# A change to a kernel

A Trainium2 kernel in raw Bass. Each change is traced through the code before it is run; then its result is given, and at the end why.

## The inputs

From the reference program:

~~~python
D_MODEL = 1024
BATCH = 1
SEQ = 256
DEPTH = 2
CHUNK = 64
Q_BLOCK = 128
NORM_EPS = 1e-6
N_MIXERS = 2
N_GDN_LAYERS = (DEPTH + 1) // 2
N_MLA_LAYERS = DEPTH // 2
GDN_K_HEADS = D_MODEL // 128
GDN_V_HEADS = 2 * GDN_K_HEADS
GDN_HEAD_K = 128
GDN_HEAD_V = 128
GDN_CONV = 4
GDN_KEY_DIM = GDN_K_HEADS * GDN_HEAD_K
GDN_VAL_DIM = GDN_V_HEADS * GDN_HEAD_V
GDN_CONV_DIM = 2 * GDN_KEY_DIM + GDN_VAL_DIM
GDN_IN_DIM = GDN_CONV_DIM + GDN_VAL_DIM + 2 * GDN_V_HEADS
MLA_HEADS = D_MODEL // 128
MLA_Q_RANK = 3 * D_MODEL // 8
MLA_KV_RANK = D_MODEL // 4
MLA_NOPE = 128
MLA_ROPE = 64
MLA_V = 128
MLA_IN_DIM = MLA_Q_RANK + MLA_KV_RANK + MLA_ROPE
ROPE_BASE = 10000.0
D_FF = -(-8 * D_MODEL // (3 * 256)) * 256
HEAD_DIM = 64
ROPE_THETA = 10000.0
BLOCK = 128
NEG_INF = -1e30
DA_HEADS = D_MODEL // (2 * HEAD_DIM)
DA_QK = DA_HEADS * 2 * HEAD_DIM
DA_V = DA_HEADS * 2 * HEAD_DIM
WINDOW = 128
SW_HEADS = D_MODEL // HEAD_DIM
SW_KV_HEADS = 4
SW_GROUP = SW_HEADS // SW_KV_HEADS
def setup_inputs(seed=0):
    out = dict(first_inputs(seed))
    for name, value in second_inputs(seed + 1).items():
        if name != "x":
            out[name + "_2"] = value
    return out
def setup_inputs(seed=0):
    import zlib
    import numpy as np
    out = dict(_drawn_inputs(seed))
    spreads = {}
    factors = {'gdn_out_norm': 2.866,
     'mla_q_norm': 8.0,
     'mla_kv_norm': 6.503,
     'ffn_norm_2': 3.323,
     'da_q_norm_2': 5.159,
     'da_k_norm_2': 5.117,
     'da_subln_2': 3.762,
     'kv_norm_2': 8.0,
     'k_norm_2': 8.0,
     'sw_q_norm_2': 8.0,
     'sw_sinks_2': 24.132}
    for name, (base, spread) in spreads.items():
        noise = np.random.default_rng([zlib.crc32(name.encode()), seed]).standard_normal(out[name].shape)
        drawn = base * np.exp(spread * noise) if base else spread * noise
        out[name] = __import__('jax').numpy.asarray(drawn.astype(out[name].dtype))
    for name, factor in factors.items():
        out[name] = (out[name] * factor).astype(out[name].dtype)
    return out
~~~

## The kernel

This version passes the check below. Parts that the changes do not touch are left out, as marked.

~~~python
from contextlib import ExitStack
import math
import concourse.bass as bass
from concourse import mybir
# ... lines 5 to 10 stand in the diff
P = 128
SEQ = 256
T = SEQ // P
D = 1024
# ... lines 15 to 17 left out
HALF = 512
# ... lines 19 to 24 left out
TAPS = 4
GH = 4
GROUPS = VH // GH
GA = GH // 2
# ... lines 29 to 31 left out
LH, NOPE, ROPE = 8, 128, 64
QR, KVR = 384, 256
LAT = QR + KVR + ROPE
HD = 64
DA_HEADS, SW_HEADS, SW_KV = 8, 16, 4
# ... lines 37 to 63 left out
class Signals:
    def __init__(self, sem):
# ... lines 66 to 77 left out
        self.dve_step = sem("dve_step")
# ... lines 79 to 108 left out
        self.sums = sem("sums")
# ... lines 110 to 113 left out
        self.ffn_act = sem("ffn_act")
        self.conv_done = sem("conv_done")
# ... lines 116 to 121 stand in the diff
        self.ba_abs = sem("ba_abs")
        self.ba_act = sem("ba_act")
# ... lines 124 to 156 left out
        self.o_psum = sem("o_psum")
# ... lines 158 to 172 left out
        self.v_ready = sem("v_ready")
        self.qr_ready = sem("qr_ready")
        self.da_copied = sem("da_copied")
# ... lines 176 to 182 left out
        self.sw_copied = sem("sw_copied")
# ... lines 184 to 186 left out
class Projection:
    def __init__(self, first, nk):
        self.first, self.nk, self.pieces = first, nk, nk
class FeedForward:
    def __init__(self, f, gu, down):
        self.f, self.gu, self.down = f, gu, down
class Transposes:
    def __init__(self, fills, banks, base, splits):
# ... lines 195 to 204 stand in the diff
        self.pT_psum = sem(f"{name}_pT_psum")
        self.pT = sem(f"{name}_pT")
        self.o_psum = sem(f"{name}_o_psum")
        self.end = sem(f"{name}_end")
class Chain:
    def __init__(self, eng, sem):
        self.eng, self.sem, self.n, self.turn = eng, sem, 0, 0
# ... lines 212 to 215 left out
    def wait(self):
        self.eng.wait_ge(self.sem, self.turn + self.n)
    def begin(self, i, per):
        self.start, self.per = self.n, per
        self.turn = i * per
    def end(self, times):
        assert self.n - self.start == self.per, (self.n - self.start, self.per)
        self.n = self.start + times * self.per
        self.turn = 0
def program(nc, a, out):
    with ExitStack() as ctx:
        def sb(name, cols, dt=F32, rows=P):
            return ctx.enter_context(nc.sbuf_tensor(name, [rows, cols], dt))
# ... lines 229 to 235 stand in the diff
        w_low = [sb(f"w_low{i}", SLOT, F32R) for i in range(SPLIT)]
        hT = sb("hT", 2 * KC * SEQ, F32R)[:, :].rearrange("p (a k n) -> p a k n", a=2, k=KC)
        with ExitStack() as under:
            arena = under.enter_context(nc.sbuf_tensor("arena", [P, 12288], F32))
        parts = sb("parts", 12288, F32R)
        work = sb("work", 11648)
        consts = sb("consts", N_CONST)
        gains = sb("gains", N_GAINS)
        convw = sb("convw", P)
# ... lines 245 to 250 stand in the diff
            return vectors[:, at:at + n]
        gfin, lam_row, alog, dtb, sinks = (vector(n) for n in ("final_norm", "da_lambda_2", "gdn_a_log", "gdn_dt_bias", "sw_sinks_2"))
        def view(region, at, *shape):
            n = 1
            for d in shape:
                n *= d
            flat = region[:, at:at + n]
            names = "abcd"[:len(shape)]
            if len(shape) == 1:
                return flat
            return flat.rearrange(f"p ({' '.join(names)}) -> p {' '.join(names)}",
                                  **{c: d for c, d in zip(names[1:], shape[1:])})
        def const(name):
            at, cols = CONST[name]
            return consts[:, at:at + cols]
        ident, ones = const("ident"), const("ones")
# ... lines 267 to 270 left out
        def cell(cols):
            at = cells[0]
            cells[0] += cols
            assert cells[0] <= 1024
            return small[:, at:at + cols]
        hn = view(arena, 8192, T, D)
        ssq, inv, rstd = cell(T), cell(T), cell(T)
        ssq_y, rs, rs_x, rs_y = cell(T), cell(T), cell(T), cell(T)
# ... lines 279 to 372 left out
        oss, oss_root = ([cell(T * GH) for _ in range(2)] for _ in range(2))
        l_cat = view(arena, 0, T, LAT)
        l_kr2 = view(arena, 1408, T, 2, ROPE)
        l_krT = view(arena, 1664, SEQ)
# ... lines 377 to 408 stand in the diff
        warm = cell(8)
        seed = cell(32)
        posf = cell(4)
        rotary = view(work, 11264, 3, 2 * T, 32)
# ... lines 413 to 442 left out
        def piece_slot(slots, n):
            k, cols, _ = pieces[n]
# ... lines 445 to 451 left out
        def quads(flat):
            return flat.rearrange("p (k n) -> p k n", k=4)
# ... lines 454 to 477 left out
        def add_transposes(fills, banks):
            base = sum(len(c.fills) for c in calls)
            split = len(fills[0][1][0][0].shape) == 3
            call = Transposes(fills, banks, base, sum(len(c.fills) for c in calls if c.splits >= 0) if split else -1)
            calls.append(call)
            return call
        def emptied(eng, g):
            eng.wait_ge(s.tp_a if g % 2 else s.tp_v, g // 2 + 1)
        def transposed(eng, call):
            end = call.base + len(call.fills) - 1
            emptied(eng, end)
            if end:
                emptied(eng, end - 1)
# ... lines 491 to 501 left out
        def empty_banks(eng, call, odd):
            for n, (_, outs) in enumerate(call.fills):
                g = call.base + n
                bank = B[call.banks[n % len(call.banks)]]
                if call.splits >= 0:
                    if odd:
                        eng.wait_ge(s.tp_psum, g + 1)
                        for dst, col, n_cols, by in outs:
                            last = nc.scalar.activation(dst[:, 0, :], bank[:, col:col + n_cols], ACT.Copy,
                                                        scale=1.0 if by is None else by)
# ... lines 512 to 523 left out
                for dst, col, n_cols, by in outs:
                    src = bank[:, col:col + n_cols]
# ... lines 526 to 530 left out
        def pair_fills(source, dst, tiles, by=None):
            fills = []
            for f in range(0, tiles, 2):
                ins = [(source(t, f + q), q * SEQ + t * P) for q in range(2) for t in range(T)]
                to = (dst[:, :, f:f + 2, :].rearrange("p a f n -> p a (f n)") if len(dst.shape) == 4
                      else dst[:, f:f + 2, :].rearrange("p f n -> p (f n)"))
                fills.append((ins, [(to, 0, HALF, by)]))
            return fills
        def norm_fills(k):
            name, row = NORM_GAINS[k]
            fills = []
            for b in range(KC // 2):
                ins = [(hn[:, t, (2 * b + q) * P:(2 * b + q + 1) * P], q * SEQ + t * P) for q in range(2) for t in range(T)]
                outs = [(hT[:, :, 2 * b + q, :], q * SEQ, SEQ, gain(name, row + 2 * b + q)) for q in range(2)]
                fills.append((ins, outs))
            return fills
# ... lines 547 to 566 stand in the diff
        def scale_outputs(tt, t):
            at = at_o[:, t, :].rearrange("p (g n) -> p g n", n=128)
            return tt(at, at, chunk_stat(0, 8)[:, t, :].unsqueeze(2).to_broadcast([P, 8, 128]), ALU.mult)
# ... lines 570 to 576 left out
        def rotate_chunk(own, tt, src, dst, pairs=halves_of, table=1):
# ... lines 578 to 588 left out
        def _(sp):
# ... lines 590 to 604 left out
        def _(pe):
            mm = nc.tensor.matmul
# ... lines 607 to 656 left out
            def turned(v):
                return lambda b, n, t: v[:, b, n, t * P:(t + 1) * P]
# ... lines 659 to 853 left out
            def ffn(F, k, after=None):
                at = F.f * GU * T
                def bank(c, t):
# ... lines 857 to 891 left out
                def hidden_in(n):
                    if n == 2:
                        turn_hidden(GU - 1)
                    if n % 2 == 0:
# ... lines 896 to 935 stand in the diff
            nc.tensor.transpose(B[1][:, 0:P], work[:, P:2 * P], ident).then_inc(s.table_psum, 1)
# ... lines 937 to 951 left out
            mm(B[4][:, T * VH:T * VH + VH], ones, gl[:, 0, :], start=True, stop=True).then_inc(s.gcum_psum, 1)
# ... lines 953 to 1022 left out
            fill_banks(pe, tp_qr)
# ... lines 1024 to 1034 stand in the diff
            ffn(ffns[1], 3, 5)
            by_tokens(a_da, HALF, lambda t: B[t], k=5)
            for c in range(1, 6):
                by_tokens(a_da + 4 * c, HALF, lambda t: B[(2 * c + t) % 8],
                          lambda t: c >= 4 and pe.wait_ge(s.da_copied, 2 * c + t - 7))
            pe.wait_ge(s.da_copied, 12)
# ... lines 1041 to 1049 stand in the diff
            transposed(pe, tp_do)
            projection(a_dout, turned(at_oT), 6)
            ffn(ffns[2], 6, 7)
            by_tokens(a_swq, HALF, lambda t: B[t], k=7)
            by_tokens(a_swq + 4, HALF, lambda t: B[2 + t])
            pe.wait_ge(s.kv_lo, 4)
            by_tokens(a_kv, HALF, lambda t: B[t], lambda t: pe.wait_ge(s.sw_copied, t + 1), src=hT2)
            pe.wait_ge(s.sw_copied, 6)
# ... lines 1058 to 1067 stand in the diff
            ffn(ffns[3], 8)
        @block.scalar
        def _(act):
            f = nc.scalar.activation
            own = Chain(act, s.act_step)
            def norm0():
                f(warm[:, 0:1], seed[:, 8:9], ACT.Sqrt)
                for t in range(T):
                    act.wait_ge(s.x_loaded, 16)
                    f(hn[:, t, :], x[:, t, :], ACT.Square, accum_out=ssq[:, t:t + 1]).then_inc(s.sq_done, 1)
# ... lines 1078 to 1081 left out
                    f(hn[:, t, 0:cols], x[:, t, 0:cols], ACT.Copy, scale=rstd[:, t:t + 1]).then_inc(s.hn_a, 1)
                empty_banks(act, tp_norm0, 1)
            def turned_high(k, t):
                for h in range(2):
                    act.wait_ge(s.xg_ready, 4 * TURN[k] + 2 * t + h + 1)
                    f(turned_tiles(hT, 0, t, h), quads(xg[:, t, h, :]), ACT.Copy).then_inc(s.h_hi, 1)
# ... lines 1088 to 1095 left out
            def projection(pr, k, done=0):
                end = pr.first + pr.pieces
# ... lines 1098 to 1107 left out
            def ffn(F, k, after=None):
                at = F.f * GU * T
                def gate(c):
                    for t in range(T):
# ... lines 1112 to 1115 left out
                        f(sg[:, c % 2, t, :], B[2 * (c % 2) + t][:, 0:256], ACT.Silu, scale=rs[:, t:t + 1]).then_inc(s.ffn_sg, 1)
                def high(c):
                    for t in range(T):
                        act.wait_ge(s.ffn_tp, at + 2 * c + t + 1)
                        f(aT[:, 0, 2 * c:2 * c + 2, t * P:(t + 1) * P], pairs(B[2 * (c % 2) + t][:, 0:256]),
                          ACT.Copy).then_inc(s.ffn_hi, 1)
                for c in range(GU + 1):
# ... lines 1123 to 1130 left out
                        high(c - 1)
                    if c < GU:
# ... lines 1133 to 1157 stand in the diff
            for n in range(SPLIT):
                split_high(act, n)
# ... lines 1160 to 1171 left out
            def tap(i):
# ... lines 1173 to 1175 left out
                f(cv[:, i % 4, :], B[6 + i % 2][:, 0:SEQ], ACT.Copy,
                  scale=cw[:, TAPS - 1, channel(i):channel(i) + 1]).then_inc(s.tap_done, 1)
# ... lines 1178 to 1193 left out
            def gate_diff(g):
                act.wait_ge(s.gb_psum, g + 1)
                for t in range(T):
                    for h in range(GH):
                        n = g * GH + h
                        last = f(g_d[:, t, h, :], B[(4 if g else 0) + t][:, h * P:(h + 1) * P], ACT.Relu, scale=-1.0,
                                 bias=gcum[:, t, n:n + 1])
# ... lines 1201 to 1369 left out
            for n in range(24):
# ... lines 1371 to 1378 left out
                used(act, a_da + n)
                banks = [B[(2 * c + t) % 8] for t in range(T)]
# ... lines 1381 to 1390 stand in the diff
            empty_banks(act, tp_do, 1)
            projection(a_dout, 6)
            ffn(ffns[2], 6, 7)
            for t in range(T):
                for h in range(2):
                    act.wait_ge(s.xkv_ready, 2 * t + h + 1)
                    f(turned_tiles(hT2, 0, t, h), quads(xg[:, t, h, :]), ACT.Copy).then_inc(s.kv_hi, 1)
            for n in range(12):
# ... lines 1399 to 1407 left out
                banks = [B[(2 * c + t) % 4] for t in range(T)]
                squared(c, lambda t: banks[t], 256 if c == 2 else HALF, 5)
                for t in range(T):
# ... lines 1411 to 1422 stand in the diff
        @block.vector
        def _(dve):
            v = nc.vector
            own = Chain(dve, s.dve_step)
            ts, tt, stt = v.tensor_scalar, v.tensor_tensor, v.scalar_tensor_tensor
            def norm0():
                for t in range(T):
# ... lines 1430 to 1432 left out
                    v.reciprocal(inv[:, t:t + 1], inv[:, t:t + 1]).then_inc(s.inv_done, 1)
                dve.wait_ge(s.rstd_done, 2)
                ts(hn[:, 1, HALF:D], x[:, 1, HALF:D], rstd[:, 1:2], None, ALU.mult).then_inc(s.hn_v, 1)
                empty_banks(dve, tp_norm0, 0)
            def residual(pr, t, done):
                if t == 0:
                    dve.wait_ge(s.sums, PROJECTIONS.index(pr.first) + 1)
# ... lines 1440 to 1495 left out
            def projection(pr, k, done=0):
                end = pr.first + pr.pieces
# ... lines 1498 to 1513 left out
            def ffn(F, k, after=None):
                at = F.f * GU * T
                def product(c):
                    for t in range(T):
                        dve.wait_ge(s.ffn_sg, at + 2 * c + t + 1)
                        g = sg[:, c % 2, t, :]
                        stt(g, B[2 * (c % 2) + t][:, 256:512], rs[:, t:t + 1], g, ALU.mult, ALU.mult).then_inc(s.ffn_prod, 1)
                def low(c):
                    for t in range(T):
                        dve.wait_ge(s.ffn_hi, at + 2 * c + t + 1)
                        hi, lo = (aT[:, b, 2 * c:2 * c + 2, t * P:(t + 1) * P] for b in range(2))
                        tt(lo, pairs(B[2 * (c % 2) + t][:, 0:256]), hi.bitcast(F32), ALU.subtract).then_inc(s.ffn_act, 1)
                for c in range(GU + 1):
# ... lines 1527 to 1532 left out
                        low(c - 1)
                    if c < GU:
# ... lines 1535 to 1573 stand in the diff
                own(ts(chunk_stat(c, n), chunk_stat(c, n), 1.0 / d, EPS, ALU.mult, ALU.add))
                own.wait()
                v.reciprocal(chunk_stat(c, n), chunk_stat(c, n)).then_inc(s.hss_inv, 1)
# ... lines 1577 to 1579 left out
            def rotate(x1, x2, o1, o2, table, t, n):
# ... lines 1581 to 1586 left out
                own(tt(o1, m[0], m[1], ALU.subtract))
                own(tt(o2, m[2], m[3], ALU.add))
                own.wait()
# ... lines 1590 to 1599 stand in the diff
            own(v.tensor_copy(gains[:, :], B[0][:, 0:N_GAINS]))
            own.wait()
            sub = gain("da_subln_2", 0)
            ts(sub, sub, 1.0 - LAMBDA_INIT, None, ALU.mult).then_inc(s.table_ready, 1)
# ... lines 1604 to 1607 left out
            def conv(i):
                n = channel(i)
                bank, c = B[6 + i % 2], cv[:, i % 4, :]
# ... lines 1611 to 1622 left out
            def scales(g):
                u = g % 2
                sums, y = kq_ssq[u], kq_root[u]
# ... lines 1626 to 1770 left out
            for g in range(GROUPS):
# ... lines 1772 to 1804 left out
                dve.wait_ge(s.o_psum, g * 2 + 1)
                rq = [per_head(q_inv[g % 2][:, t * GA:(t + 1) * GA], 2 * GD) for t in range(T)]
                tt(pairs(gd_o[g][:, 0, :]), pairs(B[2][:, :]), rq[0], ALU.mult)
                dve.wait_ge(s.o_psum, g * 2 + 2)
# ... lines 1809 to 1817 left out
            for n in range(6):
                split_low(dve, a_gout.first + n + SPLIT)
# ... lines 1820 to 1825 stand in the diff
            dve.wait_ge(s.lat_copied, 4)
            for t in range(T):
                kr = l_cat[:, t, QR + KVR:LAT].rearrange("p (n two) -> p two n", two=2)
# ... lines 1829 to 1835 left out
            v.reciprocal(lss, lss).then_inc(s.lss_inv, 1)
# ... lines 1837 to 1845 left out
            for n in range(6):
                split_low(dve, a_qup + n + SPLIT)
# ... lines 1848 to 1868 stand in the diff
                if n % 4 == 3 and c < 4:
                    dve.wait_ge(s.da_copied, 2 * c + 2)
                    lengths(c, qk_sq[:, c % 2, :, :], 8, HD)
# ... lines 1872 to 1888 stand in the diff
            own.wait()
            own(ts(chunk_stat(0, 8), chunk_stat(0, 8), 1.0 / 128, EPS, ALU.mult, ALU.add))
            own.wait()
            v.reciprocal(chunk_stat(0, 8), chunk_stat(0, 8)).then_inc(s.hss_inv, 1)
# ... lines 1893 to 1901 left out
            for t in range(T):
                for h in range(2):
                    tt(quads(xg[:, t, h, :]), quads(B[4 + 2 * t + h][:, :]), kv_gain(h), ALU.mult).then_inc(s.xkv_ready, 1)
            for t in range(T):
                for h in range(2):
# ... lines 1907 to 1912 stand in the diff
                if n % 4 == 3:
                    dve.wait_ge(s.sw_copied, 2 * c + 2)
# ... lines 1915 to 1924 left out
            dve.wait_ge(s.qk_roped, 6)
            own(rotate_chunk(own, tt, w_k, w_k2[:, :, :, 0, :]))
# ... lines 1927 to 1940 stand in the diff
        @block.gpsimd
        def _(pool):
            gp = nc.gpsimd
            own = Chain(pool, s.pool_step)
            ts, tt, copy = gp.tensor_scalar, gp.tensor_tensor, gp.tensor_copy
# ... lines 1946 to 1965 left out
            own(ts(m1, m1, -ROUND, -2 * math.pi, ALU.add, ALU.mult))
            own.wait()
            own(tt(turn_, turn_, m1, ALU.add))
# ... lines 1969 to 1986 stand in the diff
                    wide = gain_.shape[1]
                    at = groups(chunks[c], wide)
                    own(tt(at, at, gain_.unsqueeze(1).unsqueeze(1).to_broadcast([P, T, HALF // wide, wide]), ALU.mult))
                    own.wait()
                    at = groups(chunks[c])
# ... lines 1992 to 2006 stand in the diff
def constants():
# ... lines 2008 to 2011 left out
        at, cols = CONST[name]
# ... lines 2013 to 2050 left out
~~~

## The check

Each version is built for the chip and then run in the instruction-level simulator with its race detector on. The run must end, and the outputs must be finite and agree with the reference within bounds. A version can fail by a data race, a semaphore race, a deadlock, NaN or inf, wrong values, a read of memory that it has not written, or a refusal by the build. The simulator fills memory that was never written with NaN and refuses most reads of bytes that still belong to an earlier tile.

## Change 1, to the kernel above

~~~diff
--- before.py
+++ after.py
@@ -5,6 +5,7 @@
 F32 = mybir.dt.float32
 F32R = mybir.dt.float32r
 I32 = mybir.dt.int32
+BF16 = mybir.dt.bfloat16
 ALU = mybir.AluOpType
 ACT = mybir.ActivationFunctionType
 AX_X = mybir.AxisListType.X
@@ -116,6 +117,7 @@
         self.silu_done = sem("silu_done")
         self.tap_done = sem("tap_done")
         self.z_silu = sem("z_silu")
+        self.shades_ready = sem("shades_ready")
         self.mask_psum = sem("mask_psum")
         self.mask_ready = sem("mask_ready")
         self.ba_copied = sem("ba_copied")
@@ -195,10 +197,8 @@
         self.fills, self.banks, self.base = fills, banks, base
         self.splits = splits
 class Rounds:
-    def __init__(self, sem, name, rounds, scale, mask, dv, steps):
-        self.rounds, self.scale, self.mask, self.dv = rounds, scale, mask, dv
-        self.steps = steps
-        self.staged = sem(f"{name}_staged")
+    def __init__(self, sem, name, rounds, scale, masks, dv):
+        self.rounds, self.scale, self.masks, self.dv = rounds, scale, masks, dv
         self.scores = sem(f"{name}_scores")
         self.max = sem(f"{name}_max")
         self.exps = sem(f"{name}_exps")
@@ -229,7 +229,8 @@
         def sem(name):
             return ctx.enter_context(nc.semaphore(name))
         s = Signals(sem)
-        B = [ctx.enter_context(nc.psum_tensor(f"bank{i}", [P, HALF], F32)) for i in range(8)]
+        psum = ctx.enter_context(nc.psum_tensor("psum", [P, 8 * HALF], F32))
+        B = [psum[:, i * HALF:(i + 1) * HALF] for i in range(8)]
         ring = [sb(f"ring{i}", SLOT) for i in range(RING)]
         x = sb("x", T * D)[:, :].rearrange("p (t d) -> p t d", t=T)
         w_high = [sb(f"w_high{i}", SLOT, F32R) for i in range(SPLIT)]
@@ -245,6 +246,8 @@
         vectors = sb("vectors", N_VECTORS)
         small = sb("small", 1024)
         posi = sb("posi", 4, I32)
+        shades = sb("shades", 4 * P, BF16)
+        ident_b, shade_mla, shade_causal, shade_window = (shades[:, n * P:(n + 1) * P] for n in range(4))
         rope = sb("rope", 2 * 2 * T * 32)[:, :].rearrange("p (b f t n) -> p b f t n", b=2, f=2, t=T)
         def vector(name):
             at, n = VECTOR_AT[name]
@@ -377,32 +380,32 @@
         l_qr = view(arena, 1920, T, LH, ROPE)
         l_qnT = view(arena, 2944, LH, SEQ)
         l_knT = view(arena, 4992, LH, SEQ)
-        l_v = view(arena, 7040, T, LH * 128)
-        l_cqT = view(parts, 9088, 2, QR // P, SEQ)
-        l_ckvT = view(parts, 10624, 2, KVR // P, SEQ)
+        l_v = view(arena, 7040, T, LH, 129)
+        l_cqT = view(parts, 9104, 2, QR // P, SEQ)
+        l_ckvT = view(parts, 10640, 2, KVR // P, SEQ)
         l_squares = view(work, 2048, T, QR + KVR)
         l_qrT = view(work, 7936, LH // 2, SEQ)
         lss = cell(2 * T)
         at_o = view(work, 0, T, D)
         at_oT = view(parts, 0, 2, 8, SEQ)
-        at_q = view(work, 4096, 2, 2, SEQ)
-        at_qr = view(work, 5120, 2, SEQ)
-        at_k = at_qr
         at_s = view(work, 5632, 2, 2, 3 * P)
         at_pT = view(work, 7168, 2, 3 * P)
-        nmax, esum, esink, erecs = ([cell(4) for _ in range(2)] for _ in range(4))
+        at_maps = view(work, 4096, T, 2, P)
+        nmax, esum, erecs = ([cell(4).rearrange("p (t j) -> p t j", t=T) for _ in range(2)] for _ in range(3))
+        esink = [cell(4).rearrange("p (t j) -> p t j", t=T) for _ in range(4)]
         scratch = view(work, 6400, 4096)
         qk_sq = view(work, 6400, 2, T, HALF)
         rot = view(work, 8448, 4, T, HALF // 2)
-        d_qkv = view(arena, 0, T, 3072)
-        d_qT = view(arena, 6144, 8, SEQ)
-        d_kT = view(arena, 8192, 8, SEQ)
-        w_q = view(arena, 8192, T, D)
+        d_qk = view(arena, 0, T, 2048)
+        d_v = view(arena, 4096, T, DA_HEADS, 129)
+        d_qT = view(arena, 6160, 8, SEQ)
+        d_kT = view(arena, 8208, 8, SEQ)
         w_k = view(arena, 4096, T, SW_KV, HD)
-        w_v = view(arena, 4608, T, SW_KV * HD)
-        w_k2 = view(arena, 5120, T, SW_KV, 2, HD)
-        w_qT = view(arena, 6144, 8, SEQ)
-        w_kT = view(arena, 10240, SW_KV, SEQ)
+        w_v = view(arena, 4608, T, SW_KV, HD + 1)
+        w_k2 = view(arena, 5128, T, SW_KV, 2, HD)
+        w_qT = view(arena, 6152, 8, SEQ)
+        w_q = view(arena, 8200, T, D)
+        w_kT = view(arena, 10248, SW_KV, SEQ)
         hT2 = view(parts, 0, 2, KC, SEQ)
         hss = cell(64)
         lam = cell(4)
@@ -547,20 +550,29 @@
         tp_norm0 = add_transposes(norm_fills(0), [0, 1, 2, 3])
         tp_qr = add_transposes(pair_fills(lambda t, f: l_qr[:, t, 2 * f:2 * f + 2, :].rearrange("p h n -> p (h n)"), l_qrT, LH // 2), [6, 7])
         tp_lo = add_transposes(pair_fills(lambda t, f: at_o[:, t, f * P:(f + 1) * P], at_oT, 8), [0, 1, 2, 3])
-        tp_dq = add_transposes(pair_fills(lambda t, f: d_qkv[:, t, f * P:(f + 1) * P], d_qT, 8)
-                               + pair_fills(lambda t, f: d_qkv[:, t, D + f * P:D + (f + 1) * P], d_kT, 8), [0, 1, 2, 3])
+        tp_dq = add_transposes(pair_fills(lambda t, f: d_qk[:, t, f * P:(f + 1) * P], d_qT, 8)
+                               + pair_fills(lambda t, f: d_qk[:, t, D + f * P:D + (f + 1) * P], d_kT, 8), [0, 1, 2, 3])
         tp_do = add_transposes(pair_fills(lambda t, f: at_o[:, t, f * P:(f + 1) * P], at_oT, 8, gain("da_subln_2", 0)), [0, 1, 2, 3])
         tp_sq = add_transposes(pair_fills(lambda t, f: w_q[:, t, f * P:(f + 1) * P], w_qT, 8)
                                + pair_fills(lambda t, f: w_k2[:, t, f, :, :].rearrange("p a n -> p (a n)"), w_kT, SW_KV), [0, 1, 2, 3])
         tp_so = add_transposes(pair_fills(lambda t, f: at_o[:, t, f * P:(f + 1) * P], at_oT, 8), [0, 1, 2, 3])
-        lat_rounds = Rounds(sem, "la", LH // 2, (NOPE + ROPE) ** -0.5, const("mask_mla"), 128, 7)
-        da_rounds = Rounds(sem, "da", DA_HEADS, HD ** -0.5, const("mask_da"), 128, 10)
-        sw_rounds = Rounds(sem, "sw", SW_HEADS // 2, HD ** -0.5, const("mask_sw"), HD, 10)
+        lat_rounds = Rounds(sem, "la", LH // 2, (NOPE + ROPE) ** -0.5, (None, shade_mla), 128)
+        da_rounds = Rounds(sem, "da", DA_HEADS, HD ** -0.5, (None, shade_causal), 128)
+        sw_rounds = Rounds(sem, "sw", SW_HEADS // 2, HD ** -0.5, (shade_window, shade_causal), HD)
+        def score_banks(u):
+            return psum[:, 2 * u * HALF:(2 * u + 2) * HALF].rearrange("p (j n) -> p j n", j=2)
+        def outputs_of(A):
+            wide = A.dv + 1
+            both_t = psum[:, 6 * HALF:8 * HALF].rearrange("p (t n) -> p t n", t=T)[:, :, 0:2 * wide]
+            both_t = both_t.rearrange("p t (j n) -> p t j n", j=2)
+            return both_t[:, :, :, 0:A.dv], both_t[:, :, :, A.dv]
+        def keys_of(t):
+            return slice(t * P, t * P + (t + 1) * P)
         def ds(start, size):
             return bass.ds(start, size)
         def groups(flat, d=HD):
             return flat.rearrange("p t (g n) -> p t g n", n=d)
-        da_chunks = [d_qkv[:, :, c * HALF:(c + 1) * HALF] for c in range(4)]
+        da_chunks = [d_qk[:, :, c * HALF:(c + 1) * HALF] for c in range(4)]
         sw_chunks = [w_q[:, :, c * HALF:(c + 1) * HALF] for c in range(2)] + [w_k.rearrange("p t h n -> p t (h n)")]
         def out_sq(t):
             return qk_sq[:, t, :, :].rearrange("p t n -> p (t n)")
@@ -896,40 +908,43 @@
                         pe.wait_ge(s.ffn_act, at + n + 2)
                 projection(F.down, turned(aT), after, hidden_in)
             def attention(A, q, k, v):
-                def scores(u, i):
-                    pe.wait_ge(A.staged, i + 1)
+                def scores(i):
+                    u = i % 2
+                    for t in range(T):
+                        for n in range(len(q(i, 0, t))):
+                            for j in range(2):
+                                mm(B[2 * u + j][:, keys_of(t)], q(i, j, t)[n], k(i, j, t)[n], start=(n == 0), stop=False)
+                        for j in range(2):
+                            tiles_ = [(kt, A.masks[1 if kt == t else 0]) for kt in range(t + 1)]
+                            tiles_ = [(kt, shade) for kt, shade in tiles_ if shade is not None]
+                            for n, (kt, shade) in enumerate(tiles_):
+                                last = mm(B[2 * u + j][:, (t + kt) * P:(t + kt + 1) * P], ident_b, shade, start=False,
+                                          stop=(n == len(tiles_) - 1))
+                    last.then_inc(A.scores, 1)
+                def turned_maps(i):
                     for j in range(2):
-                        for t in range(T):
-                            terms = list(zip(q(u, j, t), k(u, j, t, i)))
-                            for n, (lhs, rhs) in enumerate(terms):
-                                last = mm(B[2 * u + j][:, t * P:t * P + (t + 1) * P], lhs, rhs, start=(n == 0), stop=(n == len(terms) - 1))
-                        last.then_inc(A.scores, 1)
-                def turned(u, i):
+                        pe.wait_ge(A.exps, i * 2 + j + 1)
+                        for n in range(3):
+                            last = nc.tensor.transpose(B[4 + j][:, n * P:(n + 1) * P], at_s[:, i % 2, j, n * P:(n + 1) * P], ident)
+                        last.then_inc(A.pT_psum, 1)
+                def values(i):
+                    wide = A.dv + 1
+                    if i:
+                        pe.wait_ge(A.end, i)
                     for j in range(2):
-                        pe.wait_ge(A.exps, i * 2 + (j + 1))
-                        for n in range(3):
-                            last = nc.tensor.transpose(B[4 + j][:, n * P:(n + 1) * P], at_s[:, u, j, n * P:(n + 1) * P], ident)
-                        last.then_inc(A.pT_psum, 1)
-                def values(u, i, g):
-                    pe.wait_ge(A.end, i + 1)
-                    for j in range(2):
-                        pe.wait_ge(A.pT, i * 2 + (j + 1))
+                        pe.wait_ge(A.pT, i * 2 + j + 1)
                         for t in range(T):
                             for kt in range(t + 1):
-                                last = mm(B[6][:, (2 * t + j) * A.dv:(2 * t + j + 1) * A.dv],
-                                          at_pT[:, j, (t + kt) * P:(t + kt + 1) * P], v(j, kt, i, g),
-                                          start=(kt == 0), stop=(kt == t))
+                                last = mm(B[6 + t][:, j * wide:(j + 1) * wide], at_pT[:, j, (t + kt) * P:(t + kt + 1) * P],
+                                          v(i, j, kt), start=(kt == 0), stop=(kt == t))
                     last.then_inc(A.o_psum, 1)
-                for u in range(2):
-                    scores(u, u)
-                with pe.Fori(0, A.rounds // 2 - 1) as g:
-                    for u in range(2):
-                        turned(u, g * 2 + u)
-                        scores(u, g * 2 + (u + 2))
-                        values(u, g * 2 + u, g)
-                for u in range(2):
-                    turned(u, A.rounds - 2 + u)
-                    values(u, A.rounds - 2 + u, A.rounds // 2 - 1)
+                scores(0)
+                scores(1)
+                for i in range(A.rounds):
+                    turned_maps(i)
+                    if i + 2 < A.rounds:
+                        scores(i + 2)
+                    values(i)
             pe.wait_ge(s.ident_loaded, 16)
             pe.wait_ge(s.rows_loaded, 16 * 2)
             nc.tensor.transpose(B[0][:, 0:N_GAINS], work[0:N_GAINS, 0:P], ident[0:N_GAINS, 0:N_GAINS]).then_inc(s.table_psum, 1)
@@ -1024,11 +1039,12 @@
             transposed(pe, tp_qr)
             pe.wait_ge(s.kn_ready, 4)
             pe.wait_ge(s.v_ready, 4)
+            pe.wait_ge(s.shades_ready, 1)
             attention(lat_rounds,
-                      lambda u, j, t: (at_q[:, u, j, t * P:(t + 1) * P], at_qr[64 * j:64 * j + 64, u, t * P:(t + 1) * P]),
-                      lambda u, j, t, i: (l_knT[:, ds(i * 2 + j, 1), 0:(t + 1) * P], l_krT[64 * j:64 * j + 64, 0:(t + 1) * P]),
-                      lambda j, kt, i, g: l_v[:, kt, ds(i * 256 + 128 * j, 128)])
-            pe.wait_ge(lat_rounds.end, LH // 2 + 1)
+                      lambda i, j, t: (l_qnT[:, 2 * i + j, t * P:(t + 1) * P], l_qrT[64 * j:64 * j + 64, i, t * P:(t + 1) * P]),
+                      lambda i, j, t: (l_knT[:, 2 * i + j, 0:(t + 1) * P], l_krT[64 * j:64 * j + 64, 0:(t + 1) * P]),
+                      lambda i, j, kt: l_v[:, kt, 2 * i + j, :])
+            pe.wait_ge(lat_rounds.end, LH // 2)
             fill_banks(pe, tp_lo)
             transposed(pe, tp_lo)
             projection(a_lout, turned(at_oT), 3)
@@ -1041,9 +1057,9 @@
             fill_banks(pe, tp_dq, lambda n: pe.wait_ge(s.qk_roped, n // 2 + 1))
             transposed(pe, tp_dq)
             attention(da_rounds,
-                      lambda u, j, t: (at_q[64 * j:64 * j + 64, u, 0, t * P:(t + 1) * P],),
-                      lambda u, j, t, i: (at_k[64 * j:64 * j + 64, u, 0:(t + 1) * P],),
-                      lambda j, kt, i, g: d_qkv[:, kt, ds(i * 128 + 2 * D, 128)])
+                      lambda i, j, t: (d_qT[64 * j:64 * j + 64, i, t * P:(t + 1) * P],),
+                      lambda i, j, t: (d_kT[64 * j:64 * j + 64, i, 0:(t + 1) * P],),
+                      lambda i, j, kt: d_v[:, kt, i, :])
             pe.wait_ge(s.da_normed, 1)
             pe.wait_ge(s.out_scaled, 1)
             fill_banks(pe, tp_do)
@@ -1058,10 +1074,10 @@
             fill_banks(pe, tp_sq, lambda n: pe.wait_ge(s.qk_roped, n // 2 + 5) if n < 4 else pe.wait_ge(s.sw_roped, 1))
             transposed(pe, tp_sq)
             attention(sw_rounds,
-                      lambda u, j, t: (at_q[64 * j:64 * j + 64, u, 0, t * P:(t + 1) * P],),
-                      lambda u, j, t, i: (at_k[64 * j:64 * j + 64, u, 0:(t + 1) * P],),
-                      lambda j, kt, i, g: w_v[:, kt, ds(g * HD, HD)])
-            pe.wait_ge(sw_rounds.end, SW_HEADS // 2 + 1)
+                      lambda i, j, t: (w_qT[64 * j:64 * j + 64, i, t * P:(t + 1) * P],),
+                      lambda i, j, t: (w_kT[64 * j:64 * j + 64, i // 2, 0:(t + 1) * P],),
+                      lambda i, j, kt: w_v[:, kt, i // 2, :])
+            pe.wait_ge(sw_rounds.end, SW_HEADS // 2)
             fill_banks(pe, tp_so)
             transposed(pe, tp_so)
             projection(a_sout, turned(at_oT), 8)
@@ -1133,25 +1149,20 @@
                         split_high(act, first + 2 + SPLIT)
                         split_high(act, first + 3 + SPLIT)
                 projection(F.down, after, 2)
-            def attention(A, sink=None):
-                def round_(u, i):
-                    act.wait_ge(A.max, i + 3)
+            def attention(A, sink=False):
+                for i in range(A.rounds):
+                    u = i % 2
+                    act.wait_ge(A.max, i + 1)
+                    if sink:
+                        f(esink[i % 4], esink[i % 4], ACT.Exp)
                     for j in range(2):
-                        if sink:
-                            for t in range(T):
-                                n = 2 * j + t
-                                f(esink[u][:, n:n + 1], sink(i * 2 + j), ACT.Exp, bias=nmax[u][:, n:n + 1])
                         for t in range(T):
-                            n = 2 * j + t
-                            at = at_s[:, u, j, t * P:t * P + (t + 1) * P]
-                            last = f(at, at, ACT.Exp, bias=nmax[u][:, n:n + 1], accum_out=esum[u][:, n:n + 1])
+                            last = f(at_s[:, u, j, keys_of(t)], B[2 * u + j][:, keys_of(t)], ACT.Exp, scale=A.scale,
+                                     bias=nmax[u][:, t, j:j + 1])
                         last.then_inc(A.exps, 1)
                     for j in range(2):
-                        act.wait_ge(A.pT_psum, i * 2 + (j + 1))
+                        act.wait_ge(A.pT_psum, i * 2 + j + 1)
                         f(at_pT[:, j, :], B[4 + j][:, 0:3 * P], ACT.Copy).then_inc(A.pT, 1)
-                with act.Fori(0, A.rounds // 2) as g:
-                    for u in range(2):
-                        round_(u, g * 2 + u)
             act.dma_start(consts[:, 0:P], a["consts"][:, 0:P]).then_inc(s.ident_loaded, 16)
             act.dma_start(work[0:N_GAINS, 0:P], a["gain_rows"]).then_inc(s.rows_loaded, 16)
             act.dma_start(work[:, P:2 * P], a["gdn_conv_w"].rearrange("k (t n) -> (k t) n", n=P)).then_inc(s.rows_loaded, 16)
@@ -1381,10 +1392,11 @@
                 if c < 4:
                     squared(c, lambda t: banks[t], HALF, 0)
                 for t in range(T):
-                    f(d_qkv[:, t, c * HALF:(c + 1) * HALF], banks[t][:, :], ACT.Copy, scale=rs[:, t:t + 1]).then_inc(s.da_copied, 1)
+                    dst = groups(d_qk[:, :, c * HALF:(c + 1) * HALF], P)[:, t] if c < 4 else d_v[:, t, 4 * c - 16:4 * c - 12, 0:P]
+                    f(dst, quads(banks[t][:, :]), ACT.Copy, scale=rs[:, t:t + 1]).then_inc(s.da_copied, 1)
             empty_banks(act, tp_dq, 1)
             attention(da_rounds)
-            act.wait_ge(da_rounds.end, DA_HEADS + 1)
+            act.wait_ge(da_rounds.end, DA_HEADS)
             for t in range(T):
                 f(out_sq(t), at_o[:, t, :], ACT.Square).then_inc(s.out_sq, 1)
             root(0, 8, 4)
@@ -1411,12 +1423,12 @@
                     by = rs[:, t:t + 1]
                     if c == 2:
                         f(w_k[:, t, :, :].rearrange("p h n -> p (h n)"), banks[t][:, 0:256], ACT.Copy, scale=by)
-                        f(w_v[:, t, :], banks[t][:, 256:512], ACT.Copy, scale=by).then_inc(s.sw_copied, 1)
+                        f(w_v[:, t, :, 0:HD], quads(banks[t][:, 256:512]), ACT.Copy, scale=by).then_inc(s.sw_copied, 1)
                     else:
                         f(w_q[:, t, c * HALF:(c + 1) * HALF], banks[t][:, :], ACT.Copy, scale=by).then_inc(s.sw_copied, 1)
             root(2, SW_KV, 5)
             empty_banks(act, tp_sq, 1)
-            attention(sw_rounds, lambda h: sinks[:, ds(h, 1)])
+            attention(sw_rounds, True)
             empty_banks(act, tp_so, 1)
             projection(a_sout, 8)
             ffn(ffns[3], 8)
@@ -1535,39 +1547,40 @@
                         split_low(dve, first + 2 + SPLIT)
                         split_low(dve, first + 3 + SPLIT)
                 projection(F.down, after, 2)
-            def attention(A, write, sink=None):
-                def masked(u, i):
-                    for j in range(2):
-                        dve.wait_ge(A.scores, i * 2 + (j + 1))
-                        own(stt(at_s[:, u, j, :], B[2 * u + j][:, 0:3 * P], A.scale, A.mask, ALU.mult, ALU.add))
-                        own.wait()
-                        for t in range(T):
-                            n = 2 * j + t
-                            own(v.reduce_max(nmax[u][:, n:n + 1], at_s[:, u, j, t * P:t * P + (t + 1) * P], AX_X))
-                        if sink:
-                            own.wait()
-                            own(ts(nmax[u][:, 2 * j:2 * j + 2], nmax[u][:, 2 * j:2 * j + 2], sink(i * 2 + j), None, ALU.max))
+            def attention(A, write, sink=False):
+                outs, sums = outputs_of(A)
+                def maxima(i):
+                    u = i % 2
+                    dve.wait_ge(A.scores, i + 1)
+                    for t in range(T):
+                        own(v.reduce_max(nmax[u][:, t, :], score_banks(u)[:, :, keys_of(t)], AX_X))
+                    own.wait()
+                    if not sink:
+                        ts(nmax[u], nmax[u], -A.scale, None, ALU.mult).then_inc(A.max, 1)
+                        return
+                    each = sinks[:, 2 * i:2 * i + 2].unsqueeze(1).to_broadcast([P, T, 2])
+                    own(stt(nmax[u], nmax[u], A.scale, each, ALU.mult, ALU.max))
+                    own.wait()
+                    own(tt(esink[i % 4], each, nmax[u], ALU.subtract))
                     own.wait()
                     ts(nmax[u], nmax[u], -1.0, None, ALU.mult).then_inc(A.max, 1)
-                def finished(u, i):
-                    dve.wait_ge(A.exps, i * 2 + 2)
+                def finished(i):
+                    u = i % 2
+                    dve.wait_ge(A.o_psum, i + 1)
                     if sink:
-                        own(tt(esum[u], esum[u], esink[u], ALU.add))
+                        own(tt(esum[u], sums, esink[i % 4], ALU.add))
                         own.wait()
-                    own(v.reciprocal(erecs[u], esum[u]))
+                    own(v.reciprocal(erecs[u], esum[u] if sink else sums))
                     own.wait()
-                    dve.wait_ge(A.o_psum, i + 1)
-                    write(erecs[u], i)
-                for u in range(2):
-                    masked(u, u)
-                with dve.Fori(0, A.rounds // 2 - 1) as g:
-                    own.begin(g, 2 * A.steps)
-                    for u in range(2):
-                        finished(u, g * 2 + u)
-                        masked(u, g * 2 + (u + 2))
-                own.end(A.rounds // 2 - 1)
-                for u in range(2):
-                    finished(u, A.rounds - 2 + u)
+                    write(i, outs, erecs[u]).then_inc(A.end, 1)
+                maxima(0)
+                maxima(1)
+                for i in range(A.rounds):
+                    if i + 2 < A.rounds:
+                        maxima(i + 2)
+                    finished(i)
+            def per_map(e, dv):
+                return e.unsqueeze(3).to_broadcast([P, T, 2, dv])
             def lengths(c, sq, n, d):
                 own(v.reduce_sum(chunk_stat(c, n), groups(sq, d), AX_X))
                 own.wait()
@@ -1590,10 +1603,6 @@
             own(v.memset(seed, 0.0))
             own.wait()
             v.memset(seed[:, 16:17], 0.0).then_inc(s.seeded, 1)
-            for n, A in enumerate((lat_rounds, da_rounds, sw_rounds)):
-                for u in range(2):
-                    v.memset(seed[:, 2 + 2 * n + u:3 + 2 * n + u], 0.0).then_inc(A.max, 1)
-                v.memset(seed[:, 27 + n:28 + n], 0.0).then_inc(A.end, 1)
             for n in range(SPLIT):
                 split_low(dve, n)
             dve.wait_ge(s.table_psum, 1)
@@ -1820,6 +1829,7 @@
             outputs_low(GROUPS - 1, 0)
             projection(a_gout, 1, 6)
             ffn(ffns[0], 1, 2)
+            v.memset(l_v[:, :, :, P:P + 1], 1.0)
             for n in range(6):
                 split_low(dve, a_lat + n + SPLIT)
             dve.wait_ge(s.rope_ready, 1)
@@ -1848,21 +1858,17 @@
             for c in range(2):
                 used(dve, a_kvup + 2 * c + 1)
                 for t in range(T):
-                    v.tensor_copy(l_v[:, t, c * HALF:(c + 1) * HALF], B[2 + 2 * t + c][:, :]).then_inc(s.v_ready, 1)
+                    v.tensor_copy(l_v[:, t, 4 * c:4 * c + 4, 0:P], quads(B[2 + 2 * t + c][:, :])).then_inc(s.v_ready, 1)
                 for n in range(2):
                     split_low(dve, a_kvup + 2 * c + n + SPLIT)
             empty_banks(dve, tp_qr, 0)
-            def lat_write(erec, i):
-                for j in range(2):
-                    for t in range(T):
-                        n = 2 * j + t
-                        last = ts(at_o[:, t, ds(i * 256 + j * 128, 128)], B[6][:, (2 * t + j) * 128:(2 * t + j + 1) * 128],
-                                  erec[:, n:n + 1], None, ALU.mult)
-                last.then_inc(lat_rounds.end, 1)
+            def lat_write(i, outs, e):
+                return tt(at_o[:, :, 2 * i * P:2 * (i + 1) * P].rearrange("p t (j n) -> p t j n", j=2), outs, per_map(e, P), ALU.mult)
             attention(lat_rounds, lat_write)
             empty_banks(dve, tp_lo, 0)
             projection(a_lout, 3)
             ffn(ffns[1], 3, 5)
+            v.memset(d_v[:, :, :, P:P + 1], 1.0)
             for n in range(24):
                 split_low(dve, a_da + n + SPLIT)
                 c = n // 4
@@ -1872,17 +1878,14 @@
                 elif n % 4 == 1 and 1 <= c <= 4:
                     scaled(c - 1, da_chunks[c - 1], 8, 0).then_inc(s.qk_scaled, 1)
             empty_banks(dve, tp_dq, 0)
-            def da_write(erec, i):
-                own(ts(erec[:, 2:4], erec[:, 2:4], lam[:, 3:4], None, ALU.mult))
-                for t in range(T):
-                    own(ts(at_o[:, t, ds(i * 128, 128)], B[6][:, (2 * t) * 128:(2 * t + 1) * 128], erec[:, t:t + 1], None, ALU.mult))
-                own.wait()
-                for t in range(T):
-                    last = stt(at_o[:, t, ds(i * 128, 128)], B[6][:, (2 * t + 1) * 128:(2 * t + 2) * 128], erec[:, 2 + t:3 + t],
-                               at_o[:, t, ds(i * 128, 128)], ALU.mult, ALU.add)
-                last.then_inc(da_rounds.end, 1)
+            def da_write(i, outs, e):
+                own(ts(e[:, :, 1], e[:, :, 1], lam[:, 3:4], None, ALU.mult))
+                own.wait()
+                own(tt(at_maps, outs, per_map(e, P), ALU.mult))
+                own.wait()
+                return tt(at_o[:, :, i * P:(i + 1) * P], at_maps[:, :, 0, :], at_maps[:, :, 1, :], ALU.add)
             attention(da_rounds, da_write)
-            dve.wait_ge(da_rounds.end, DA_HEADS + 1)
+            dve.wait_ge(da_rounds.end, DA_HEADS)
             for t in range(T):
                 dve.wait_ge(s.out_sq, t + 1)
                 own(v.reduce_sum(chunk_stat(0, 8)[:, t, :], out_sq(t).rearrange("p (g n) -> p g n", n=128), AX_X))
@@ -1907,6 +1910,7 @@
                     dve.wait_ge(s.kv_hi, 2 * t + h + 1)
                     tt(turned_tiles(hT2, 1, t, h), quads(xg[:, t, h, :]), turned_tiles(hT2, 0, t, h).bitcast(F32),
                        ALU.subtract).then_inc(s.kv_lo, 1)
+            v.memset(w_v[:, :, :, HD:HD + 1], 1.0)
             for n in range(12):
                 split_low(dve, a_swq + n + SPLIT)
                 c = n // 4
@@ -1927,14 +1931,9 @@
             own.wait()
             v.tensor_copy(w_k2[:, :, :, 1, :], w_k2[:, :, :, 0, :]).then_inc(s.sw_roped, 1)
             empty_banks(dve, tp_sq, 0)
-            def sw_write(erec, i):
-                for j in range(2):
-                    for t in range(T):
-                        n = 2 * j + t
-                        last = ts(at_o[:, t, ds(i * 128 + j * HD, HD)], B[6][:, (2 * t + j) * HD:(2 * t + j + 1) * HD],
-                                  erec[:, n:n + 1], None, ALU.mult)
-                last.then_inc(sw_rounds.end, 1)
-            attention(sw_rounds, sw_write, lambda h: sinks[:, ds(h, 1)])
+            def sw_write(i, outs, e):
+                return tt(at_o[:, :, i * P:(i + 1) * P].rearrange("p t (j n) -> p t j n", j=2), outs, per_map(e, HD), ALU.mult)
+            attention(sw_rounds, sw_write, True)
             empty_banks(dve, tp_so, 0)
             projection(a_sout, 8)
             ffn(ffns[3], 8)
@@ -1969,18 +1968,12 @@
             own.wait()
             own(ts(turn_, turn_, PI_IN, -PI_IN, ALU.min, ALU.max))
             ts(ang, ang, PI_IN, -PI_IN, ALU.min, ALU.max).then_inc(s.angles, 1)
-            def stage(A, copies):
-                with pool.Fori(0, A.rounds // 2) as g:
-                    for u in range(2):
-                        i = g * 2 + u
-                        pool.wait_ge(A.max, i + 1)
-                        for dst, src in copies(u, i, g):
-                            last = copy(dst, src)
-                        last.then_inc(A.staged, 1)
+            copy(ident_b, ident)
+            copy(shade_mla, const("mask_mla")[:, 0:P])
+            copy(shade_causal, const("mask_da")[:, 0:P])
+            copy(shade_window, const("mask_sw")[:, P:2 * P]).then_inc(s.shades_ready, 1)
             pool.wait_ge(s.qup_copied, 4)
             rotate_chunk(own, tt, l_qraw, l_qr, evens_odds, 0).then_inc(s.qr_ready, 1)
-            transposed(pool, tp_qr)
-            stage(lat_rounds, lambda u, i, g: [(at_q[:, u, :, :], l_qnT[:, ds(i * 2, 2), :]), (at_qr[:, u, :], l_qrT[:, ds(i, 1), :].rearrange("p a n -> p (a n)"))])
             def roped(chunks, gains_, before):
                 for c, gain_ in enumerate(gains_):
                     pool.wait_ge(s.qk_scaled, before + c + 1)
@@ -1992,15 +1985,9 @@
                     rotate_chunk(own, tt, at, at).then_inc(s.qk_roped, 1)
                     pool.wait_ge(s.qk_roped, before + c + 1)
             roped(da_chunks, [vector("da_q_norm_2")] * 2 + [vector("da_k_norm_2")] * 2, 0)
-            transposed(pool, tp_dq)
-            stage(da_rounds, lambda u, i, g: [(at_q[:, u, 0, :], d_qT[:, ds(i, 1), :].rearrange("p a n -> p (a n)")),
-                                           (at_k[:, u, :], d_kT[:, ds(i, 1), :].rearrange("p a n -> p (a n)"))])
             pool.wait_ge(s.hss_ready, 5)
             scale_outputs(tt, 1).then_inc(s.out_scaled, 1)
             roped(sw_chunks, [vector("sw_q_norm_2")] * 2, 4)
-            transposed(pool, tp_sq)
-            stage(sw_rounds, lambda u, i, g: [(at_q[:, u, 0, :], w_qT[:, ds(i, 1), :].rearrange("p a n -> p (a n)")),
-                                           (at_k[:, u, :], w_kT[:, ds(g, 1), :].rearrange("p a n -> p (a n)"))])
 _LAYERS = ["gdn_w_in", "gdn_conv_w", "gdn_w_out", "mla_w_in", "mla_w_q_up", "mla_w_kv_up", "mla_w_out", "da_w_qkv_2",
            "da_w_o_2", "sw_w_q_2", "sw_w_o_2"]
 _PLAIN = ["x", "ffn_w_gate_up", "ffn_w_down", "w_gate_up_2", "w_down_2", "w_kv_2"]
~~~

### Trace

1. The hunks, in order.
   - BF16 and semaphore `shades_ready` are added. `Rounds` loses `staged`, `steps` and one mask, and gains a mask pair.
   - The eight bank tensors become one `psum` of 8*512 fp32, with slices `B[i]`.
   - `shades` is new: 512 bf16 columns, 1024 bytes per partition.
   - Views move: `l_v` [T,8,129] at 7040, `l_cqT` 9104, `l_ckvT` 10640, `d_qk`, `d_v` 4096, `d_qT` 6160, `d_kT` 8208, `w_v` 4608, `w_k2` 5128, `w_qT` 6152, `w_q` 8200, `w_kT` 10248, `at_maps` at work 4096. The staging views go.
   - PE attention is unrolled, adds masks by matmul, and writes banks 6 and 7.
   - ACT exponentiates straight from PSUM. DVE takes maxima from PSUM, and sums come from a ones column.
   - The seed increments of `A.max` and `A.end` go.
   - DVE memsets ones columns. Pool's staging goes, and four shade copies arrive.

2. PSUM size and banks. 8*512*4 = 16384 bytes is the whole partition, and each `B[i]` starts on a 2 KiB boundary. Output rows are 2*129 = 258 columns, or 130 for sw, so each matmul stays in one bank. The read over two banks is a VectorE read, not a matmul. Legal.

3. Arena spans. `arena` leaves its inner stack before `parts` is allocated, so the two share bytes. `l_v`: 7040+2*8*129 = 9104, where `l_cqT` starts. `l_cqT` +1536 = 10640, and `l_ckvT` +1024 = 11664, below 12288. `d_qk` ends at 4096, `d_v` at 6160, `d_qT` at 8208, `d_kT` at 10256. `w_k` ends at 4608, `w_v` at 5128, `w_k2` at 6152, `w_qT` at 8200, `w_q` at 10248, `w_kT` at 11272. No live pair printed overlaps.

4. Are the ones columns written before use and after the old reader? The memset of `l_v` follows `ffn(ffns[0], 1, 2)` on DVE. That call ends with the down projection, whose residual needs the finished PE sums, so reads of `aT` in the shared bytes are over. `v_ready` increments later on the same DVE queue, and PE waits for 4. `d_v` and `w_v` have the same shape: PE reaches them through `transposed`, which waits on DVE's later `tp_v`. The ACT copies touch only columns 0:P or 0:HD. Covered.

5. Score groups. For t=0 in MLA, each bank gets nope with start, rope, then `ident_b` times shade on 0:128. For t=1, start on 128:384 clears the bank's bits, but the t=0 region is complete and keeps its data. The mask then adds at 256:384, whose bits are set. Does anything else start in that bank between? The j loop alternates banks 2u and 2u+1, so no. In sw, t=1 adds the window shade at 128:256 and the causal one at 256:384. In MLA and da the 128:256 columns never see stop=True; the Trainium skill's PSUM page says that on hardware `last_mm` has no effect and a synchronised partial read is allowed.

6. Mask values. The shades take mask columns 0:P (the t=0 tile) and P:2P for sw (the t=1, kt=0 tile). ident.T @ shade = shade. Scaling now follows the mask, so the mask shrinks by 0.072 or 0.125. The constants are in omitted lines; a large negative such as -1e30 still exponentiates to 0. bf16 carries its range, and both operands of that matmul are bf16.

7. The round protocol, lat with 4 rounds. PE issues scores(0), scores(1). DVE maxima(0) waits scores 1, maxima(1) waits 2. ACT waits max 1, reads banks 0 and 1, exps 1 and 2. PE turned_maps(0) waits exps 1, 2 and then issues scores(2) to banks 0, 1, whose readers are done: DVE's maxima came before max 1 and ACT's reads before exps 2. values(0) waits pT 1, 2 and no end. DVE maxima(2) waits scores 3, finished(0) waits o_psum 1, end 1. values(1) waits end 1. Middle i=2: turned_maps waits exps 5, 6; values waits end 2. Last i=3: values waits end 3, and PE then waits end 4. No cycle; every wait has its count.

8. Buffer reuse. `nmax[u]` is rewritten by maxima(i+2) after scores(i+2), itself after exps(i). `at_s[u]` is rewritten by ACT in i+2 after pT_psum of i. `at_pT` for i+1 waits pT_psum of i+1, which PE completes after values(i), since matmuls complete in program order. Banks 4, 5 are rewritten after pT of the round before. `esink` has 4 slots; maxima(i+4) comes after finished(i) on DVE. Nothing is left open.

9. Banks 6, 7 at first use. lat: `tp_qr` used them and `transposed(pe, tp_qr)` waits both emptiers. da: da_copied 12 covers c=3. sw: banks 4 to 7 were read for `xkv_ready`, ordered before kv_lo 4. Closed.

10. Without Pool staging, who orders `l_qnT` for PE? Pool used to wait only `qup_copied` 4, `tp_qr` and a pre-seeded max. Pool still waits `qup_copied` before `qr_ready`, the source of `tp_qr`. The PE wait before `fill_banks(pe, tp_qr)` is omitted, but PE reads `l_qr` there. `l_qrT` at work 7936:8960 overlaps `rot` from 8448; Pool's next use waits `qk_scaled`, long after lat attention.

11. DVE operands. `stt` takes nmax*scale max sink; esink = sink - m, exponentiated by ACT; esum = sums + esink. Each of these has one PSUM input at most. `outs` is [P,2,2,dv], three free dims, matching `per_map`. reduce_max gives [P,2] from [P,2,keys]. For da, `e[:, :, 1]` is scaled, waited, multiplied into `at_maps` (4096:4608, below `at_s` 5632), waited, then added. sw round i uses kv head i//2 in both K and V, as 4 query heads share one. Values match the old arithmetic.

12. Pool's shade copies read `ident` and three masks. `ident` arrives by ACT's DMA on `ident_loaded`; does Pool wait for it and for the masks' load? Pool's opening lines 1946 to 1965 are omitted, and the diff adds no wait. The printed lines neither close this nor show a race. The other half holds: `shades_ready` is on the last copy, and PE waits for it before attention.

13. Space and small cells: `shades` adds 1 KiB, cells grow from 32 to 40 columns; totals cannot be formed here.

14. Forecast. The traced protocol, layouts and arithmetic hold. The riskiest access a pass must survive is Pool's early read of `ident` and the masks, whose ordering wait sits in omitted lines; PE's direct reads of `l_qnT` and `l_qrT` are closed by `transposed(pe, tp_qr)`. A pass is the likelier result, with a data race on `ident` as the main alternative.

Verdict before the run: it passes the check (chance of passing: 66 in 100).

### Result

The version passed the check. It also gave the right result on a Trainium2 chip.

## Why change 1 passed

A near version failed with a data race:

~~~text
RaceCondition: Single-core race (core 0)
WRITE(small) without proper synchronization with prior op READ(small) which is DVE instruction #1311, but this WRITE is only synchronized with DVE instructions through #1310.
Prior Instruction I-14467 : DVE TensorTensor wait:S[sw_o_psum]>=1 out=[dt.float32@small_set+706:[[1024, 128], [1, 4]]] in=[dt.float32@psum_set+3136:[[4096, 128], [512, 2], [65, 2]], dt.float32@small_set+714:[[1024, 128], [1, 4]]] op=AluOpType.add  update:S[dve_step]++1
Current Instruction I-11605 : ACT Activation wait:S[sw_max]>=3 out=[dt.float32@small_set+714:[[1024, 128], [1, 4]]] in=[dt.float32@small_set+714:[[1024, 128], [1, 4]], 0, 1, 0] func=ActivationFunctionType.Exp 
~~~

From that version to this one:

~~~diff
--- before.py
+++ after.py
@@ -392,5 +392,6 @@
         at_pT = view(work, 7168, 2, 3 * P)
         at_maps = view(work, 4096, T, 2, P)
-        nmax, esum, esink, erecs = ([cell(4).rearrange("p (t j) -> p t j", t=T) for _ in range(2)] for _ in range(4))
+        nmax, esum, erecs = ([cell(4).rearrange("p (t j) -> p t j", t=T) for _ in range(2)] for _ in range(3))
+        esink = [cell(4).rearrange("p (t j) -> p t j", t=T) for _ in range(4)]
         scratch = view(work, 6400, 4096)
         qk_sq = view(work, 6400, 2, T, HALF)
@@ -1154,5 +1155,5 @@
                     act.wait_ge(A.max, i + 1)
                     if sink:
-                        f(esink[u], esink[u], ACT.Exp)
+                        f(esink[i % 4], esink[i % 4], ACT.Exp)
                     for j in range(2):
                         for t in range(T):
@@ -1561,5 +1562,5 @@
                     own(stt(nmax[u], nmax[u], A.scale, each, ALU.mult, ALU.max))
                     own.wait()
-                    own(tt(esink[u], each, nmax[u], ALU.subtract))
+                    own(tt(esink[i % 4], each, nmax[u], ALU.subtract))
                     own.wait()
                     ts(nmax[u], nmax[u], -1.0, None, ALU.mult).then_inc(A.max, 1)
@@ -1568,5 +1569,5 @@
                     dve.wait_ge(A.o_psum, i + 1)
                     if sink:
-                        own(tt(esum[u], sums, esink[u], ALU.add))
+                        own(tt(esum[u], sums, esink[i % 4], ALU.add))
                         own.wait()
                     own(v.reciprocal(erecs[u], esum[u] if sink else sums))
~~~

The easiest place to break was the sink term, because the new DVE loop runs `maxima(i + 2)` before `finished(i)`. ACT turns the difference into an exponential in place as soon as `A.max` reaches i + 1, while `finished(i)` reads it only after `A.o_psum` reaches i + 1.

With two slots, round 2 shares a slot with round 0. The near version's message shows this pair. The DVE add waiting `sw_o_psum>=1` is `finished(0)`, reading `small_set+714`. The ACT `Exp` waiting `sw_max>=3` is round 2, writing the same four columns. Nothing makes ACT wait for that add. `maxima(2)` had also already overwritten round 0's value on DVE.

This version has four slots, indexed `esink[i % 4]` at all three uses. Round 4 is the first to reuse slot 0, and `maxima(4)` is issued in trip 2, after `finished(0)` in trip 0. The `own.wait()` after the `esum` add, and those before the `A.max` increment, put that read before ACT's round 4 write. In the other direction, `finished(i)` sees ACT's exponential through exps, the transposes, pT and `A.o_psum`. `nmax[u]` may keep two slots because `finished` does not read it, and `maxima(i + 2)` waits for scores that PE issues only after ACT's `A.exps` of round i.

The deciding rule comes from the message: a write must be synchronized with the earlier read on the other engine. The order that meets it comes from the code.

The trace in hindsight. The forecast was right. Step 8 decided it: "`esink` has 4 slots; maxima(i+4) comes after finished(i) on DVE" is the closure the near version lacked. It states only the DVE order. ACT's wait on `A.max` carries that order across to ACT, and the step leaves this unsaid. Step 14 named Pool's read of `ident` as the riskiest access instead. Steps 6, 10 and 12 rested partly on left-out lines: the mask constants, the PE wait before `fill_banks(pe, tp_qr)`, and Pool's opening lines. The passed check found no race in Pool's shade copies and accepted the mask values for its inputs; the waits themselves remain unprinted. The chip run gave the right result.

To carry over. When a loop is reordered so that round i + 2 is prepared before round i is finished, list each per-round buffer that the preparation writes and the finish still reads, and check that its slot count is at least the number of rounds alive at once (three here), for writes by the other engine too.
